# Forward pass of convolution-recurrence, HGRN and latent-attention blocks with MLPs

A Trainium2 kernel in raw Bass, and a series of changes to it. Each change is traced through the code, then its result is given.

The kernel keeps a 512-token activation `X` in SBUF and runs a sequence of mixing, HGRN, latent-attention and MLP blocks over it. The sync engine streams weight chunks into the two slots of `raw`; the scalar engine copies each into `w_hi` and the Pool engine puts the remainder into `w_lo`, so that a product is three float32r matmuls per contraction tile. Each engine has its own program inside one block, with hardware loops over tiles and heads, and the SBUF buffers of later blocks are placed by hand over those of earlier ones. Order between engines, and between most dependent instructions of one engine, comes from counted semaphores such as `lo_done`, `halves` and the MLP's `r`, `t`, `fh`, `fl` and `dn`. Several of these start with a credit, and `at` adds the counts of earlier stages of the same kind.

## The inputs

The reference program's inputs, by name, type and shape:

~~~text
x: float32 [1, 512, 1024]
g_mix: float32 [1, 1024]
w_in: float32 [1, 1024, 7168]
b_in: float32 [1, 7168]
conv_a_w: float32 [1, 31, 1024]
conv_a_b: float32 [1, 1024]
ln_g: float32 [1, 1024]
ln_b: float32 [1, 1024]
w_a_out: float32 [1, 1024, 1024]
conv_b_w: float32 [1, 4, 1536]
conv_b_b: float32 [1, 1536]
w_rg_a: float32 [1, 16, 96, 96]
b_rg_a: float32 [1, 1536]
w_rg_x: float32 [1, 16, 96, 96]
b_rg_x: float32 [1, 1536]
lam: float32 [1, 1536]
w_b_out: float32 [1, 1536, 1024]
w_o: float32 [1, 1024, 1024]
g_mlp: float32 [1, 1024]
w_1: float32 [1, 1024, 4096]
w_2: float32 [1, 4096, 1024]
g_final: float32 [1024]
hgrn_norm_2: float32 [1, 1024]
hgrn_w_q_2: float32 [1, 1024, 1024]
hgrn_w_f_2: float32 [1, 1024, 1024]
hgrn_w_i_2: float32 [1, 1024, 1024]
hgrn_w_g_2: float32 [1, 1024, 1024]
hgrn_g_norm_2: float32 [1, 128]
hgrn_w_o_2: float32 [1, 1024, 1024]
hgrn_lb_logits_2: float32 [2, 1024]
mla_norm_2: float32 [1, 1024]
mla_w_dq_2: float32 [1, 1024, 256]
mla_q_norm_2: float32 [1, 256]
mla_w_uq_2: float32 [1, 256, 3072]
mla_w_o_2: float32 [1, 2048, 1024]
kv_in_norm_2: float32 [1024]
kv_w_dkv_2: float32 [1024, 320]
kv_norm_2: float32 [256]
kv_w_uk_2: float32 [256, 2048]
kv_w_uv_2: float32 [256, 2048]
mlp_norm_2: float32 [2, 1024]
mlp_w_up_2: float32 [2, 1024, 4096]
mlp_w_down_2: float32 [2, 4096, 1024]
final_norm_2: float32 [1024]
~~~

## The kernel

This version passes the check below. Parts that the changes do not touch are left out, as marked.

~~~python
from contextlib import ExitStack
import numpy as np
import concourse.bass as bass
from concourse import mybir
P = 128
T = 512
TB = T // P
D = 1024
KD = D // P
D_RNN = 1536
RT = D_RNN // P
TAPS_A = 31
TAPS_B = 4
HEADS_H = 8
HEADS_M = 16
NOPE, ROPE = 128, 64
LORA = 256
D_FF = 4096
Q_FF = D_FF // 4
SCALE = float(NOPE + ROPE) ** -0.5
LEVELS = (64, 32, 16, 8, 4, 2, 1)
EPS = 1e-6
# ... lines 23 to 25 left out
ALU = mybir.AluOpType
ACT = mybir.ActivationFunctionType
AX = mybir.AxisListType.X
VECTOR_WIDTHS = [
# ... lines 30 to 35 left out
COLUMN = {}
# ... lines 37 to 40 left out
N_COLUMNS = _at
CHUNKS = [("ug", 8), ("xb", 6), ("band", 4), ("saya", 8), ("sb", 4), ("gb", 6), ("bo", 8), ("wo", 4),
          ("mlp0", 32), ("hg", 16), ("hwo", 4), ("mlp1", 32), ("kvq", 4), ("att", 8), ("mwo", 8),
          ("mlp2", 32)]
FIRST = {}
# ... lines 46 to 49 left out
N_CHUNKS = _at
BAND = [(0, 0), (1, 0), (0, 1), (1, 1), (2, 1), (1, 2), (2, 2)]
def build_program(nc, a, out):
    ctx = ExitStack()
    with ctx:
        top = [nc.sbuf_base + (-nc.sbuf_base) % 32]
        def place(name, shape, dt, at=None):
            size = int(np.prod(shape[1:])) * (1 if dt == U8 else 4)
            where = top[0] if at is None else at
            if at is None:
                top[0] += size + (-size) % 32
            return nc.alloc_sbuf_tensor_at(name, list(shape), dt, offset=where), where
        def sem(name):
            return ctx.enter_context(nc.semaphore(name))
# ... lines 64 to 72 left out
        X, _ = place("X", [P, KD, T], F32)
        XH, a_xh = place("XH", [P, KD, T], F32R)
        XL, _ = place("XL", [P, KD, T], F32R)
        S = top[0]
        TILE = T * 4
        x_tm, _ = place("x_tm", [P, TB, D], F32, S)
        CO, _ = place("CO", [P, KD, T], F32, S)
        UH, _ = place("UH", [P, KD, T], F32R, S)
        SBG, _ = place("SBG", [P, KD, T], F32, S)
        at_u = S + KD * TILE
        PAD_A, PAD_B = TAPS_A - 1, 32
        U, _ = place("U", [P, KD, PAD_A + T], F32, at_u)
        UL, _ = place("UL", [P, KD, T], F32R, at_u)
        VA, _ = place("VA", [P, 4, T], F32, at_u + KD * (PAD_A + T) * 4)
        M, _ = place("M", [P, KD, T], F32, at_u + KD * TILE)
        at_g = at_u + 2 * KD * TILE
        XBR, _ = place("XBR", [P, RT, 4 + T], F32, at_g)
        VGH, _ = place("VGH", [P, RT, T], F32R, at_g)
        VH, _ = place("VH", [P, 3, T], F32R, at_g)
        VL, _ = place("VL", [P, 3, T], F32R, at_g + 3 * TILE)
        LR, _ = place("LR", [P, 6, T], F32, at_g + 6 * TILE)
        at_v = at_g + RT * (4 + T) * 4
        V, _ = place("V", [P, RT, T], F32, at_v)
        VGL, _ = place("VGL", [P, RT, T], F32R, at_v)
        at_end = at_v + RT * TILE
        MH, _ = place("MH", [P, KD, T], F32R, S)
        ML, _ = place("ML", [P, KD, T], F32R, at_u)
        FH, _ = place("FH", [P, KD, T], F32R, S)
        FL, _ = place("FL", [P, KD, T], F32R, S + KD * TILE)
        base = S
        OH, _ = place("OH", [P, KD, T], F32R, base)
        OL, _ = place("OL", [P, KD, T], F32R, base + 8 * TILE)
        HQ, _ = place("HQ", [P, 2, T], F32, base + 16 * TILE)
        HK, _ = place("HK", [P, 2, T], F32, base + 18 * TILE)
        HF, _ = place("HF", [P, 2, T], F32, base + 20 * TILE)
        HGATE, _ = place("HGATE", [P, 2, T], F32, base + 22 * TILE)
        HV, _ = place("HV", [P, TB, 256], F32, base + 24 * TILE)
        HE, _ = place("HE", [P, 8, T], F32, base + 26 * TILE)
        HP, _ = place("HP", [P, T], F32, base + 34 * TILE)
        HQD, _ = place("HQD", [P, T], F32, base + 35 * TILE)
        HKD, _ = place("HKD", [P, T], F32, base + 36 * TILE)
        HEB, _ = place("HEB", [P, T], F32, base + 37 * TILE)
        HKT, _ = place("HKT", [P, 3, P], F32, base + 38 * TILE)
        HS, _ = place("HS", [P, 3, P], F32, base + 39 * TILE)
        HSG, _ = place("HSG", [P, 4, T], F32, base + 40 * TILE)
        masks, _ = place("masks", [P, 8, P], U8, base + 44 * TILE)
        reset, _ = place("reset", [P, T], F32, base + 45 * TILE)
        AH, _ = place("AH", [P, HEADS_M, T], F32R, a_xh)
        AL, _ = place("AL", [P, HEADS_M, T], F32R, S)
        base = S + 16 * TILE
        KN, _ = place("KN", [P, 4, T], F32, base)
        QN, _ = place("QN", [P, 4, T], F32, base + 4 * TILE)
        VT, _ = place("VT", [P, TB, 512], F32, base + 8 * TILE)
        PM, _ = place("PM", [P, TB, T], F32, base + 12 * TILE)
        PT, _ = place("PT", [P, TB, T], F32, base + 16 * TILE)
        QR, _ = place("QR", [P, 4, T], F32, base + 20 * TILE)
        KR, _ = place("KR", [P, T], F32, base + 24 * TILE)
# ... lines 130 to 133 left out
        CKH, _ = place("CKH", [P, 2, T], F32R, base + 28 * TILE)
        CKL, _ = place("CKL", [P, 2, T], F32R, base + 30 * TILE)
        CQH, _ = place("CQH", [P, 2, T], F32R, a_tmp)
        CQL, _ = place("CQL", [P, 2, T], F32R, a_tmp + 2 * TILE)
        CK, _ = place("CK", [P, 4, T], F32, S + 8 * TILE)
# ... lines 139 to 141 left out
        ps = ctx.enter_context(nc.psum_tensor("ps", [P, 8, T], F32))
# ... lines 143 to 154 left out
        S_ = {}
        def s_(name):
            if name not in S_:
                S_[name] = sem(name)
            return S_[name]
# ... lines 160 to 166 left out
        def signals(n, what):
            if kind_of[n] == "norm":
                if what in ("hi", "lo"):
                    return 0 if n in ("n_fin0", "n_fin1") else KD
                if n == "n_mla" and what != "t":
                    return 0
                return 1 if what in ("std", "inv") else KD
            if kind_of[n] == "small":
                return 1 if what in ("mean", "std", "inv") else 2
            return {"mlp": {"r": 4 + 32, "t": 32, "fh": 32, "fl": 4 + 32, "dn": 4 + 32}, "sum": {"x": 4 + KD}}[kind_of[n]][what]
        def sig(n, what):
            return s_(kind_of[n] + "_" + what)
        def at(n, what, value):
            stages = kinds[kind_of[n]]
            return sig(n, what), value + sum(signals(m, what) for m in stages[:stages.index(n)])
        def half_at(c, j=1):
            return 2 * c + (5 + j)
        def col(name, k=0, n=1):
            return vec[:, COLUMN[name] + k:COLUMN[name] + k + n]
        def dcol(name, k):
            return vec[:, bass.ds(k + COLUMN[name], 1)]
        def w8(t, s, n):
            v = t[:, s].rearrange("p (k n) -> p k n", k=8)
            return [v[:, k, n * P:(n + 1) * P] for k in range(8)]
        def w1(t, s, kt):
            v = t[:, s, 0:kt * P].rearrange("p (k n) -> p k n", k=kt)
            return [v[:, k] for k in range(kt)]
        class Count:
            def __init__(self, eng, name):
                self.eng, self.sem, self.at = eng, s_(name), 0
            def put(self, instruction):
                instruction.then_inc(self.sem, 1)
                self.at = self.at + 1
                return self.at
            def wait(self, value=None):
                self.eng.wait_ge(self.sem, self.at if value is None else value)
        def norm_act(act, n, ready, split=True, squares=True):
            if squares:
                for k in range(KD):
                    act.wait_ge(*ready(k))
                    if k >= 2:
                        act.wait_ge(*at(n, "mean", k - 1))
                    act.activation(tmp[:, k % 2], X[:, k], ACT.Square).then_inc(sig(n, "sq"), 1)
                act.wait_ge(*at(n, "mean", KD))
                act.activation(rst[:, 0], ps[:, 7], ACT.Sqrt, bias=col("eps"), scale=1.0 / D)\
                    .then_inc(sig(n, "std"), 1)
            if split:
                for k in range(KD):
                    act.wait_ge(*at(n, "t", k + 1))
                    act.activation(XH[:, k], tmp[:, 2 + k % 2], ACT.Copy).then_inc(sig(n, "hi"), 1)
        def norm_pe(pe, n):
            for k in range(KD):
                pe.wait_ge(*at(n, "sq", k + 1))
                pe.matmul(ps[:, 7], ones[:], tmp[:, k % 2], start=k == 0, stop=k == KD - 1)\
                    .then_inc(sig(n, "mean"), 1)
        def norm_dve(dve, n, gain, off=0, split=True, invert=True):
            if invert:
                dve.wait_ge(*at(n, "std", 1))
                dve.reciprocal(rst[:, 1], rst[:, 0]).then_inc(sig(n, "inv"), 1)
                dve.wait_ge(*at(n, "inv", 1))
            for k in range(KD + 1):
                if k < KD:
                    if split and k >= 2:
                        dve.wait_ge(*at(n, "lo", k - 1))
                    dve.scalar_tensor_tensor(tmp[:, 2 + k % 2] if split else X[:, k], X[:, k],
                                             col(gain, off + k), rst[:, 1], ALU.mult, ALU.mult)\
                        .then_inc(sig(n, "t"), 1)
                if split and k >= 1:
                    dve.wait_ge(*at(n, "hi", k))
                    dve.tensor_tensor(XL[:, k - 1], tmp[:, 2 + (k - 1) % 2], XH[:, k - 1].bitcast(F32),
                                      ALU.subtract).then_inc(sig(n, "lo"), 1)
        block = ctx.enter_context(nc.Block())
        @block.sync
        def _(sp):
            sp.dma_start(x_tm[:], a["x"].rearrange("b (t p) d -> p (b t) d", p=P)).then_inc(x_in, 16)
            sp.dma_start(vec[:], a["vectors"]).then_inc(consts_in, 16)
            sp.dma_start(ident[:], a["ident"]).then_inc(consts_in, 16)
            sp.dma_start(ones[:], a["ones"]).then_inc(consts_in, 16)
            def slot_free(c):
                sp.wait_ge(lo_done, c + 1)
            def load8(c, s, w, col0, row0=0):
                slot_free(c)
                v = raw[:, s].rearrange("p (k n) -> p k n", k=8)
                for h in range(2):
                    sp.dma_start(v[:, 4 * h:4 * h + 4],
                                 w[bass.ds(row0 + 512 * h, 512), bass.ds(col0, 256)]
                                 .rearrange("(k p) n -> p k n", p=P)).then_inc(raw_in[s], 16)
            def load1(c, s, w, col0, kt):
                slot_free(c)
                v = raw[:, s, 0:kt * P].rearrange("p (k n) -> p k n", k=kt)
                for h in range(2):
                    sp.dma_start(v[:, h * kt // 2:(h + 1) * kt // 2],
                                 w[h * kt * P // 2:(h + 1) * kt * P // 2, bass.ds(col0, P)]
                                 .rearrange("(k p) n -> p k n", p=P)).then_inc(raw_in[s], 16)
            w_in = a["w_in"]
            c = FIRST["ug"]
            with sp.Fori(0, 4) as i:
                load8(2 * i + c, 0, w_in, i * 256)
                load8(2 * i + c + 1, 1, w_in, i * 256 + D)
            c = FIRST["xb"]
            with sp.Fori(0, 3) as i:
                for s in range(2):
                    load8(2 * i + c + s, s, w_in, i * 512 + 256 * s + 2 * D)
            c = FIRST["band"]
            with sp.Fori(0, 2) as i:
                for s in range(2):
                    slot_free(2 * i + c + s)
                    sp.wait_ge(band_zero, s + 1)
                    n = 0
# ... lines 276 to 285 left out
                                        raw[r % P:r % P + r1 - r, s, b * P + q % P:b * P + q % P + q1 - q],
                                        w[bass.ds(i * 8 + 4 * s + j, 1), r - 96 * j:r1 - 96 * j,
                                          q - 96 * j:q1 - 96 * j].rearrange("h r q -> (h r) q"))\
                                        .then_inc(band_in, 16)
                                    n += 16
                                    q = q1
                                r = r1
                    sp.wait_ge(band_in, i * (2 * n) + n * (s + 1))
                    sp.sem_inc(raw_in[s], 32)
            c = FIRST["saya"]
            with sp.Fori(0, 4) as i:
                load8(2 * i + c, 0, w_in, i * 256 + 2 * D + 2 * D_RNN)
                load8(2 * i + c + 1, 1, a["w_a_out"], i * 256)
            c = FIRST["sb"]
            with sp.Fori(0, 2) as i:
                for s in range(2):
                    load8(2 * i + c + s, s, w_in, i * 512 + 256 * s + 3 * D + 2 * D_RNN)
            c = FIRST["gb"]
            with sp.Fori(0, 3) as i:
                for s in range(2):
                    load8(2 * i + c + s, s, w_in, i * 512 + 256 * s + 2 * D + D_RNN)
            c = FIRST["bo"]
            with sp.Fori(0, 4) as i:
                for s in range(2):
                    load1(2 * i + c + s, s, a["w_b_out"], i * 256 + P * s, RT)
            c = FIRST["wo"]
            with sp.Fori(0, 2) as i:
                for s in range(2):
                    load8(2 * i + c + s, s, a["w_o"], i * 512 + 256 * s)
            def load_mlp(c, up, down):
                with sp.Fori(0, 4) as q:
                    with sp.Fori(0, 2) as i:
                        for s in range(2):
                            load8(8 * q + 2 * i + c + s, s, up, q * Q_FF + i * 512 + 256 * s)
                    with sp.Fori(0, 2) as i:
                        for s in range(2):
                            load8(8 * q + 2 * i + c + 4 + s, s, down, i * 512 + 256 * s, q * Q_FF)
            load_mlp(FIRST["mlp0"], a["w_1"], a["w_2"])
            sp.wait_ge(*at("mlp0", "dn", 4 + 32))
            sp.dma_start(masks[:], a["level_masks"]).then_inc(hconst_in, 16)
            sp.dma_start(reset[:], a["reset"]).then_inc(hconst_in, 16)
            c = FIRST["hg"]
            with sp.Fori(0, 4) as i:
                for n, w in enumerate(("hgrn_w_q_2", "hgrn_w_f_2", "hgrn_w_g_2", "hgrn_w_i_2")):
                    load8(4 * i + c + n, n % 2, a[w], i * 256)
            c = FIRST["hwo"]
            with sp.Fori(0, 2) as i:
                for s in range(2):
                    load8(2 * i + c + s, s, a["hgrn_w_o_2"], i * 512 + 256 * s)
            load_mlp(FIRST["mlp1"], a["mlp_w_up_2"][0], a["mlp_w_down_2"][0])
            sp.wait_ge(*at("mlp1", "dn", 4 + 32))
            sp.dma_start(cos_t[:], a["cos"]).then_inc(mconst_in, 16)
# ... lines 338 to 340 left out
            c = FIRST["kvq"]
            load8(c, 0, a["kv_w_dkv_2"], 0)
            slot_free(c + 1)
            v = raw[:, 1, 0:8 * P].rearrange("p (k n) -> p k n", k=8)
            for h in range(2):
# ... lines 346 to 351 left out
            with sp.Fori(0, 4) as i:
                slot_free(2 * i + c)
                for h, w in enumerate(("kv_w_uk_2", "kv_w_uv_2")):
                    sp.dma_start(raw[:, 0, h * 1024:(h + 1) * 1024].rearrange("p (k n) -> p k n", k=2),
# ... lines 356 to 379 left out
            def split_lo(c, s):
                pool.wait_ge(hi_done, c + 1)
                pool.tensor_tensor(w_lo[:, s], raw[:, s], w_hi[:, s].bitcast(F32), ALU.subtract)\
                    .then_inc(lo_done, 1)
# ... lines 384 to 393 left out
        def _(act):
            def split_hi(c, s):
                act.wait_ge(raw_in[s], 16 * (c - s) + 32)
                act.wait_ge(halves, 2 * c + 2)
                act.activation(w_hi[:, s], raw[:, s], ACT.Copy).then_inc(hi_done, 1)
# ... lines 399 to 514 left out
            def ahead(c, n):
                with act.Fori(0, n) as i:
                    for s in range(2):
                        split_hi(2 * i + c + s + 2, s)
            ahead(FIRST["wo"], 2)
            def mlp_act(n):
                c = FIRST[n]
                act.sem_inc(sig(n, "r"), 4)
                with act.Fori(0, 4) as q:
                    with act.Fori(0, 2) as i:
                        for j in range(4):
                            act.wait_ge(halves, half_at(8 * q + 2 * i + c + j // 2, j % 2))
                            act.wait_ge(*at(n, "fl", 8 * q + 4 * i + j + 1))
                            act.activation(tmp[:, j], ps[:, j], ACT.Relu).then_inc(sig(n, "r"), 1)
                            act.wait_ge(*at(n, "t", 8 * q + 4 * i + j + 1))
                            act.activation(FH[:, bass.ds(4 * i + j, 1)], tmp[:, j:j + 1], ACT.Copy)\
                                .then_inc(sig(n, "fh"), 1)
                            if j % 2:
                                split_hi(8 * q + 2 * i + c + j // 2 + 2, j // 2)
# ... lines 534 to 544 left out
            with act.Fori(0, 4) as i:
# ... lines 546 to 565 left out
                for n in range(2):
# ... lines 567 to 573 left out
                    for l in range(len(LEVELS)):
                        act.wait_ge(s_("h_arg"), 14 * h + 2 * l + 2)
                        act.activation(HE[:, l], HE[:, l], ACT.Exp).then_inc(s_("h_e"), 1)
                    act.wait_ge(s_("h_kt"), 3 * h + 3)
                    act.activation(HKT[:], ps[:, 7, 0:384].rearrange("p (b d) -> p b d", b=3), ACT.Copy)\
# ... lines 579 to 590 left out
            def small_norm_act(n, ready):
                for k in range(2):
                    act.wait_ge(halves, ready[k])
                    act.activation(CK[:, k], ps[:, k], ACT.Copy).then_inc(sig(n, "c"), 1)
                for k in range(2):
                    act.activation(tmp[:, k], ps[:, k], ACT.Square).then_inc(sig(n, "sq"), 1)
                act.wait_ge(*at(n, "mean", 1))
                act.activation(rst[:, 0], ps[:, 7], ACT.Sqrt, bias=col("eps"), scale=1.0 / LORA)\
                    .then_inc(sig(n, "std"), 1)
            small_norm_act("ckv", [half_at(c, 0), half_at(c, 1)])
            split_hi(c + 2, 0)
            for k in range(2):
                act.wait_ge(*at("ckv", "t", k + 1))
                act.activation(CKH[:, k], CK[:, 2 + k], ACT.Copy).then_inc(sig("ckv", "hi"), 1)
            act.wait_ge(halves, half_at(c + 1))
            act.activation(QR[:, 2], ps[:, 2], ACT.Copy).then_inc(s_("kr_raw"), 1)
# ... lines 607 to 611 left out
            for k in range(2):
                act.wait_ge(*at("cq", "t", k + 1))
                act.activation(CQH[:, k], CK[:, 2 + k], ACT.Copy).then_inc(sig("cq", "hi"), 1)
            c = FIRST["att"]
            act.sem_inc(s_("a_exp"), 4)
# ... lines 617 to 632 left out
                def exps(h):
                    for b in range(TB):
                        act.wait_ge(s_("a_nmax"), 16 * i + 4 * h + b + 1)
                        act.wait_ge(s_("a_pt"), 16 * i + 4 * h + b + 1)
                        act.activation(PM[:, b, 0:(b + 1) * P], ps[:, b, 0:(b + 1) * P], ACT.Exp,
                                       bias=small[:, 100 + b:101 + b], scale=SCALE,
                                       accum_out=small[:, 104 + b:105 + b]).then_inc(s_("a_exp"), 1)
                def turned(h):
                    for b in range(TB):
                        act.wait_ge(s_("a_pt"), 16 * i + 4 * h + b + 5)
                        act.wait_ge(s_("a_pv"), 4 * i + h + 1)
                        act.activation(PT[:, 0:b + 1, b * P:(b + 1) * P],
                                       ps[:, 4 + b % 2, 0:(b + 1) * P].rearrange("p (j q) -> p j q", q=P),
                                       ACT.Copy).then_inc(s_("a_ptc"), 1)
                def out_hi(h):
                    act.wait_ge(s_("a_pv"), 4 * i + h + 2)
                    act.activation(AH[:, bass.ds(4 * i + h, 1)], ps[:, 6:7], ACT.Copy).then_inc(s_("ah_done"), 1)
# ... lines 650 to 662 left out
        def _(dve):
# ... lines 664 to 817 left out
            dve.wait_ge(s_("vg_lo"), 2 + RT)
            dve.sem_inc(s_("m_done"), 4)
            dve.sem_inc(s_("yb_evac"), 4)
            c = FIRST["bo"]
            with dve.Fori(0, 2) as i:
# ... lines 823 to 831 left out
                        .then_inc(s_("ml_done"), 1)
            def residual(n, c, per, banks_free):
                xs = sig(n, "x")
                dve.wait_ge(*banks_free)
                dve.sem_inc(xs, 4)
                with dve.Fori(0, 2) as i:
                    for j in range(4):
                        dve.wait_ge(halves, half_at(2 * i + c + j // 2, j % 2) if per == 2 else half_at(4 * i + c + j))
                        dve.tensor_tensor(X[:, bass.ds(4 * i + j, 1)], X[:, bass.ds(4 * i + j, 1)], ps[:, j:j + 1], ALU.add)\
                            .then_inc(xs, 1)
            def mlp_dve(n):
                c = FIRST[n]
                dve.sem_inc(sig(n, "fl"), 4)
                dve.sem_inc(sig(n, "dn"), 4)
                with dve.Fori(0, 4) as q:
                    with dve.Fori(0, 2) as i:
                        for j in range(5):
                            f = 8 * q + 4 * i + j
                            if j < 4:
                                dve.wait_ge(*at(n, "r", f + 5))
                                dve.tensor_tensor(tmp[:, j], tmp[:, j], tmp[:, j], ALU.mult).then_inc(sig(n, "t"), 1)
                            if j >= 1:
                                dve.wait_ge(*at(n, "fh", f))
                                dve.tensor_tensor(FL[:, bass.ds(4 * i + j - 1, 1)], tmp[:, j - 1:j],
                                                  FH[:, bass.ds(4 * i + j - 1, 1)].bitcast(F32), ALU.subtract)\
                                    .then_inc(sig(n, "fl"), 1)
                    with dve.Fori(0, 2) as i:
                        for j in range(4):
                            dve.wait_ge(halves, half_at(8 * q + 2 * i + c + 4 + j // 2, j % 2))
                            dve.tensor_tensor(X[:, bass.ds(4 * i + j, 1)], X[:, bass.ds(4 * i + j, 1)], ps[:, j:j + 1],
                                              ALU.add).then_inc(sig(n, "dn"), 1)
            residual("wo", FIRST["wo"], 2, (s_("yb_evac"), 4 + KD))
            norm_dve(dve, "n_mlp0", "g_mlp")
            mlp_dve("mlp0")
            norm_dve(dve, "n_fin0", "g_final", split=False)
            norm_dve(dve, "n_hg", "hgrn_norm_2")
            dve.tensor_tensor(small[:, 80:88], col("hgrn_lb_logits_2", 0, 8), col("hgrn_lb_logits_2", 8, 8), ALU.subtract)\
                .then_inc(s_("lb_in"), 1)
            dve.wait_ge(s_("lb_done"), 1)
            dve.tensor_scalar(small[:, 112:120], small[:, 88:96], -1.0, 1.0, ALU.mult, ALU.add).then_inc(s_("lb_1m"), 1)
            dve.memset(HP[:], 0.0).then_inc(s_("h_p0"), 1)
            dve.wait_ge(s_("lb_1m"), 1)
            dve.wait_ge(s_("h_p0"), 1)
            dve.wait_ge(hconst_in, 32)
            dve.sem_inc(s_("hq_done"), 2)
            dve.sem_inc(s_("hg_done"), 2)
            dve.sem_inc(s_("ho_done"), 2)
            dve.sem_inc(s_("h_g_free"), 2)
            c = FIRST["hg"]
            with dve.Fori(0, 4) as i:
                for n in range(2):
                    dve.wait_ge(s_("hq_sg"), 2 * i + n + 1)
                    dve.tensor_tensor(HQ[:, n], ps[:, n], HSG[:, n], ALU.mult).then_inc(s_("hq_done"), 1)
                hc = s_("h_f")
                for n in range(2):
                    h = 2 * i + n
                    dve.wait_ge(s_("hf_sg"), h + 1)
# ... lines 889 to 897 left out
                for n in range(2):
# ... lines 899 to 907 left out
                    for l, m in enumerate(LEVELS):
                        bv = b.rearrange("p (g u t) -> p g u t", u=2, t=m)
                        ev = HE[:, l].rearrange("p (g u t) -> p g u t", u=2, t=m)
                        ref = bv[:, :, 0, m - 1:m].to_broadcast([P, T // (2 * m), m])
                        dve.tensor_tensor(ev[:, :, 0], ref, bv[:, :, 0], ALU.subtract).then_inc(s_("h_arg"), 1)
# ... lines 913 to 916 left out
                    dve.tensor_tensor(HKD[:], HKD[:], HK[:, n], ALU.mult).then_inc(s_("h_kd"), 1)
                    for l, m in enumerate(LEVELS):
                        ev = HE[:, l].rearrange("p (g u t) -> p g u t", u=2, t=m)
                        qv = HQ[:, n].rearrange("p (g u t) -> p g u t", u=2, t=m)
                        kv = HK[:, n].rearrange("p (g u t) -> p g u t", u=2, t=m)
                        dve.wait_ge(s_("h_e"), 7 * h + l + 1)
                        dve.tensor_tensor(ev[:, :, 0], ev[:, :, 0], kv[:, :, 0], ALU.mult).then_inc(s_("h_qk"), 1)
                        dve.tensor_tensor(ev[:, :, 1], ev[:, :, 1], qv[:, :, 1], ALU.mult).then_inc(s_("h_qk"), 1)
                    for l in range(len(LEVELS) + 1):
                        dve.wait_ge(s_("h_g"), 8 * h + l + 1)
                        if l:
                            dve.wait_ge(s_("h_g_free"), 8 * h + l + 2)
                        dve.copy_predicated(HP[:].rearrange("p (c t) -> p c t", t=P),
                                            masks[:, l:l + 1].to_broadcast([P, TB, P]),
                                            ps[:, 4 + l % 2].rearrange("p (c t) -> p c t", t=P)).then_inc(s_("h_g_free"), 1)
                    for b_ in range(3):
                        dve.wait_ge(s_("h_st"), 3 * h + b_ + 1)
                        dst = HS[:, b_]
                        if b_ == 0:
                            dve.tensor_copy(dst, ps[:, 7, 384:512]).then_inc(s_("h_s"), 1)
                        else:
                            dve.wait_ge(s_("h_s"), 3 * h + b_)
                            dve.scalar_tensor_tensor(dst, HS[:, b_ - 1], HEB[:, b_ * P + P - 1:b_ * P + P], ps[:, 7, 384:512],
                                                     ALU.mult, ALU.add).then_inc(s_("h_s"), 1)
                    dve.wait_ge(s_("h_std"), h + 1)
# ... lines 942 to 954 left out
            def small_norm_dve(n, gain, hi, lo, inv):
                dve.wait_ge(*at(n, "std", 1))
                dve.reciprocal(inv, rst[:, 0]).then_inc(sig(n, "inv"), 1)
                dve.wait_ge(*at(n, "inv", 1))
                for k in range(2):
                    dve.scalar_tensor_tensor(CK[:, 2 + k], CK[:, k], col(gain, k), inv, ALU.mult, ALU.mult)\
                        .then_inc(sig(n, "t"), 1)
                for k in range(2):
                    dve.wait_ge(*at(n, "hi", k + 1))
                    dve.tensor_tensor(lo[:, k], CK[:, 2 + k], hi[:, k].bitcast(F32), ALU.subtract).then_inc(sig(n, "lo"), 1)
            small_norm_dve("ckv", "kv_norm_2", CKH, CKL, tmp[:, 0])
            dve.wait_ge(mconst_in, 64)
# ... lines 967 to 989 left out
                def row_max(h):
                    for b in range(TB):
                        t = 16 * i + 4 * h + b
                        dg = ps[:, b, b * P:(b + 1) * P]
                        dve.wait_ge(s_("a_qk"), t + 1)
                        dve.tensor_tensor(dg, dg, neg_t[:], ALU.add).then_inc(s_("a_mask"), 1)
                        dve.wait_ge(s_("a_mask"), t + 1)
                        dve.tensor_reduce(small[:, 96 + b:97 + b], ps[:, b, 0:(b + 1) * P], AX, ALU.max)\
                            .then_inc(s_("a_max"), 1)
                        dve.wait_ge(s_("a_max"), t + 1)
                        dve.tensor_scalar(small[:, 100 + b:101 + b], small[:, 96 + b:97 + b], -SCALE, None, ALU.mult)\
                            .then_inc(s_("a_nmax"), 1)
                def scale_rows(h):
                    for b in range(TB):
                        t = 16 * i + 4 * h + b
                        dve.wait_ge(s_("a_exp"), t + 5)
                        dve.reciprocal(small[:, 108 + b:109 + b], small[:, 104 + b:105 + b]).then_inc(s_("a_rs"), 1)
                        dve.wait_ge(s_("a_rs"), t + 1)
                        dve.tensor_scalar(PM[:, b, 0:(b + 1) * P], PM[:, b, 0:(b + 1) * P], small[:, 108 + b:109 + b], None,
                                          ALU.mult).then_inc(s_("a_pm"), 1)
# ... lines 1010 to 1022 left out
        def _(pe):
# ... lines 1024 to 1026 left out
            for k in range(KD):
# ... lines 1028 to 1031 left out
                mm.then_inc(s_("x_turned"), 1)
            def product(dst, his, los, xh, xl, start=True, stop=True):
                n = len(his)
                for k in range(n):
                    pe.matmul(dst, his[k], xh[k], start=start and k == 0, stop=False)
                    pe.matmul(dst, his[k], xl[k], start=False, stop=False)
                    mm = pe.matmul(dst, los[k], xh[k], start=False, stop=stop and k == n - 1)
                return mm
            def product_x(dst, his, los, xh, xl, start=True, stop=True):
                n = len(his)
                for k in range(n):
                    pe.matmul(dst, xh[k], his[k], start=start and k == 0, stop=False)
                    pe.matmul(dst, xh[k], los[k], start=False, stop=False)
                    mm = pe.matmul(dst, xl[k], his[k], start=False, stop=stop and k == n - 1)
                return mm
            def tiles(t, n=KD, first=0):
                return [t[:, first + k] for k in range(n)]
            def chunk_in(c):
                pe.wait_ge(lo_done, c + 3)
            def half8(s, n, bank, xh, xl):
                product(ps[:, bank], w8(w_hi, s, n), w8(w_lo, s, n), tiles(xh), tiles(xl)).then_inc(halves, 1)
            norm_pe(pe, "n_mix")
            pe.wait_ge(*at("n_mix", "lo", KD))
            def plain(c, iters, ev, xh, xl):
                with pe.Fori(0, iters) as i:
                    for j in range(4):
                        if j % 2 == 0:
                            chunk_in(2 * i + c + j // 2)
                        pe.wait_ge(*ev(4 * i + j + 1))
                        half8(j // 2, j % 2, j, xh, xl)
# ... lines 1062 to 1096 left out
            def single(c, kt, ev, xh, xl):
                with pe.Fori(0, 2) as i:
                    for j in range(4):
                        chunk_in(4 * i + c + j)
                        pe.wait_ge(*ev(4 * i + j + 1))
                        h, l = w1(w_hi, j % 2, kt), w1(w_lo, j % 2, kt)
                        n = kt // 2
                        product(ps[:, j], h[:n], l[:n], tiles(xh, n), tiles(xl, n), stop=False).then_inc(halves, 1)
                        product(ps[:, j], h[n:], l[n:], tiles(xh, n, n), tiles(xl, n, n), start=False).then_inc(halves, 1)
            pe.wait_ge(s_("vg_lo"), 2 + RT)
            single(FIRST["bo"], RT, lambda v: (s_("yb_evac"), v), VGH, VGL)
            pe.wait_ge(s_("ml_done"), KD)
            plain(FIRST["wo"], 2, lambda v: at("wo", "x", v), MH, ML)
            def mlp_pe(n):
                c = FIRST[n]
                with pe.Fori(0, 4) as q:
                    with pe.Fori(0, 2) as i:
                        for j in range(4):
                            if j % 2 == 0:
                                chunk_in(8 * q + 2 * i + c + j // 2)
                            pe.wait_ge(*at(n, "dn", 8 * q + j + 1))
                            pe.wait_ge(*at(n, "r", 8 * q + 4 * i + j + 1))
                            half8(j // 2, j % 2, j, XH, XL)
                    pe.wait_ge(*at(n, "fl", 8 * q + 12))
                    with pe.Fori(0, 2) as i:
                        for j in range(4):
                            if j % 2 == 0:
                                chunk_in(8 * q + 2 * i + c + 4 + j // 2)
                            pe.wait_ge(*at(n, "dn", 8 * q + 4 * i + j + 1))
                            half8(j // 2, j % 2, j, FH, FL)
            norm_pe(pe, "n_mlp0")
            pe.wait_ge(*at("n_mlp0", "lo", KD))
            mlp_pe("mlp0")
            norm_pe(pe, "n_fin0")
            norm_pe(pe, "n_hg")
            pe.wait_ge(*at("n_hg", "lo", KD))
            c = FIRST["hg"]
            with pe.Fori(0, 4) as i:
                for n in range(4):
                    chunk_in(4 * i + c + n)
                    for j in range(2):
# ... lines 1138 to 1156 left out
                for n in range(2):
# ... lines 1158 to 1173 left out
                    for b in range(3):
                        if b:
                            pe.wait_ge(s_("h_s"), 3 * h + b)
                        pe.matmul(ps[:, 7, 384:512], HKT[:, b], hv[b], start=True, stop=True).then_inc(s_("h_st"), 1)
                    pe.wait_ge(s_("h_g_free"), 8 * h + 10)
                    pe.wait_ge(s_("h_s"), 3 * h + 3)
# ... lines 1180 to 1185 left out
                    pe.wait_ge(s_("h_sq"), h + 1)
                    pe.matmul(ps[:, 7], ones[:], tmp[:, 0], start=True, stop=True).then_inc(s_("h_mean"), 1)
            pe.wait_ge(s_("ho_done"), 2 + HEADS_H)
            plain(FIRST["hwo"], 2, lambda v: at("hwo", "x", v), OH, OL)
# ... lines 1190 to 1198 left out
            def one_tile(c, s, bank):
                chunk_in(c)
                h, l = w1(w_hi, s, 8), w1(w_lo, s, 8)
                product(ps[:, bank], h[:4], l[:4], tiles(XH, 4), tiles(XL, 4), stop=False).then_inc(halves, 1)
                product(ps[:, bank], h[4:], l[4:], tiles(XH, 4, 4), tiles(XL, 4, 4), start=False).then_inc(halves, 1)
            def small_norm_pe(n):
                for k in range(2):
                    pe.wait_ge(*at(n, "sq", k + 1))
                    mm = pe.matmul(ps[:, 7], ones[:], tmp[:, k], start=k == 0, stop=k == 1)
                mm.then_inc(sig(n, "mean"), 1)
            one_tile(c + 1, 1, 2)
            small_norm_pe("ckv")
            pe.wait_ge(mconst_in, 64)
            pe.wait_ge(s_("kr_raw"), 1)
            pe.matmul(ps[:, 3], swap_t[:], QR[:, 2], start=True, stop=True).then_inc(s_("kr_swap"), 1)
            pe.wait_ge(*at("n_mla", "lo", KD))
            one_tile(c + 2, 0, 0)
# ... lines 1216 to 1221 left out
            with pe.Fori(0, 4) as i:
                def part(t, s, at, k, step, n):
                    return [t[:, s, at + q * step:at + q * step + n] for q in range(k)]
# ... lines 1225 to 1247 left out
                for h in range(2):
                    pe.wait_ge(s_("qr_raw"), 2 * i + h + 1)
                    pe.matmul(ps[:, 6 + h], swap_t[:], QR[:, 2 + h], start=True, stop=True).then_inc(s_("qr_swap"), 1)
                def scores(h):
                    r = slice(ROPE * (h % 2), ROPE * (h % 2) + ROPE)
                    for b in range(TB):
                        n = (b + 1) * P
                        pe.wait_ge(s_("a_exp"), 16 * i + 4 * h + b + 1)
                        pe.matmul(ps[:, b, 0:n], QN[:, h, b * P:n], KN[:, h, 0:n], start=True, stop=False)
                        pe.matmul(ps[:, b, 0:n], QR[r, h // 2, b * P:n], KR[r, 0:n], start=False, stop=True)\
                            .then_inc(s_("a_qk"), 1)
                def turn(h):
                    for b in range(TB):
                        t = 16 * i + 4 * h + b
                        pe.wait_ge(s_("a_pm"), t + 1)
                        pe.wait_ge(s_("a_ptc"), t + 1)
                        for j in range(b + 1):
                            mm = pe.transpose(ps[:, 4 + b % 2, j * P:(j + 1) * P], PM[:, b, j * P:(j + 1) * P], ident[:])
                        mm.then_inc(s_("a_pt"), 1)
                def weigh(h):
                    pe.wait_ge(s_("a_ptc"), 16 * i + 4 * h + 6)
                    pe.wait_ge(s_("al_done"), 4 * i + h + 1)
                    for j in range(TB):
                        mm = pe.matmul(ps[:, 6, j * P:T], VT[:, j, h * P:(h + 1) * P], PT[:, j, j * P:T],
                                       start=j == 0, stop=j == TB - 1)
                    mm.then_inc(s_("a_pv"), 1)
# ... lines 1274 to 1286 left out
            norm_pe(pe, "n_fin1")
            pe.wait_ge(*at("n_fin1", "t", KD))
            for g in range(TB * 2):
                b = g // 2
                if g >= 4:
                    pe.wait_ge(s_("y_out"), g - 3)
                for j in range(4):
                    mm = pe.transpose(ps[:, g % 4, j * P:(j + 1) * P], X[:, 4 * (g % 2) + j, b * P:(b + 1) * P], ident[:])
                mm.then_inc(s_("y_turned"), 1)
def level_masks():
    s, t = np.arange(P)[:, None], np.arange(P)[None, :]
    out = [(s // (2 * m) == t // (2 * m)) & (s % (2 * m) < m) & (t % (2 * m) >= m) for m in LEVELS]
    return np.ascontiguousarray(np.stack(out + [s == t], axis=1).astype(np.uint8))
def rotary():
    half = ROPE // 2
    inv_freq = np.float32(10000.0) ** (-np.arange(half, dtype=np.float32) / np.float32(half))
    ang = (np.arange(T, dtype=np.float32)[:, None] * inv_freq[None, :]).T
    cos, sin = np.cos(ang), np.sin(ang)
    swap = np.zeros((P, P), np.float32)
    swap[np.arange(P), np.arange(P) ^ half] = 1.0
    return np.concatenate([cos] * 4), np.concatenate([-sin, sin] * 2), swap
def constants():
    cos, sin, swap = rotary()
    r = np.ones((P, T), np.float32)
    r[:, ::P] = 0.0
    return {
        "ident": np.eye(P, dtype=np.float32), "ones": np.ones((P, P), np.float32),
        "level_masks": level_masks(), "reset": r, "cos": cos, "sin": sin, "swap": swap,
        "neg": np.triu(np.full((P, P), -1e30, np.float32), 1),
    }
def pack_vectors(inputs):
    cols = []
    for name, n in VECTOR_WIDTHS:
        if name == "eps":
            v = np.full((P, 1), EPS, np.float32)
        elif name in ("conv_a_w", "conv_b_w"):
            w = np.asarray(inputs[name])[0]
            v = w.reshape(w.shape[0], -1, P).transpose(2, 1, 0).reshape(P, n)
        else:
            v = np.asarray(inputs[name]).reshape(n, P).T
        cols.append(v)
    return np.ascontiguousarray(np.concatenate(cols, axis=1))
WEIGHTS = ["w_in", "w_a_out", "w_rg_a", "w_rg_x", "w_b_out", "w_o", "w_1", "w_2", "hgrn_w_q_2", "hgrn_w_f_2",
           "hgrn_w_i_2", "hgrn_w_g_2", "hgrn_w_o_2", "mla_w_dq_2", "mla_w_uq_2", "mla_w_o_2"]
PLAIN = ["x", "kv_w_dkv_2", "kv_w_uk_2", "kv_w_uv_2", "mlp_w_up_2", "mlp_w_down_2"]
def kernel(**inputs):
# ... lines 1333 to 1339 left out
    for name, v in arrays.items():
        sent[f"in_{name}"] = v
        ap = nc.dram_tensor(f"in_{name}", v.shape, mybir.dt.from_np(v.dtype), kind="ExternalInput").ap()
        aps[name] = ap[0] if name in WEIGHTS else ap
    out = nc.dram_tensor("out_0", (1, T, D), F32, kind="ExternalOutput").ap()
# ... lines 1345 to 1348 left out
~~~

## The check

Each version is built for the chip and then run in the instruction-level simulator with its race detector on. The run must end, and the outputs must be finite and agree with the reference within bounds. A version can fail by a data race (a PSUM bank conflict among them), a semaphore race, a deadlock, NaN or inf, wrong values, a read of memory that it has not written, or a refusal by the build. The simulator fills memory that was never written with NaN and refuses most reads of bytes that still belong to an earlier tile.

## Change 1, to the kernel above

This one passes the check and is taken as given; a later change starts from it.

~~~diff
--- before.py
+++ after.py
@@ -244,8 +244,9 @@
             sp.dma_start(ones[:], a["ones"]).then_inc(consts_in, 16)
             def slot_free(c):
                 sp.wait_ge(lo_done, c + 1)
-            def load8(c, s, w, col0, row0=0):
-                slot_free(c)
+            def load8(c, s, w, col0, row0=0, waited=False):
+                if not waited:
+                    slot_free(c)
                 v = raw[:, s].rearrange("p (k n) -> p k n", k=8)
                 for h in range(2):
                     sp.dma_start(v[:, 4 * h:4 * h + 4],
~~~

## Change 2, on top of change 1

~~~diff
--- before.py
+++ after.py
@@ -296,7 +296,9 @@
             c = FIRST["saya"]
             with sp.Fori(0, 4) as i:
                 load8(2 * i + c, 0, w_in, i * 256 + 2 * D + 2 * D_RNN)
-                load8(2 * i + c + 1, 1, a["w_a_out"], i * 256)
+                slot_free(2 * i + c + 1)
+                sp.sem_inc(s_("w_a_slot"), 1)
+                load8(2 * i + c + 1, 1, a["w_a_out"], i * 256, waited=True)
             c = FIRST["sb"]
             with sp.Fori(0, 2) as i:
                 for s in range(2):
@@ -323,7 +325,7 @@
                             load8(8 * q + 2 * i + c + 4 + s, s, down, i * 512 + 256 * s, q * Q_FF)
             load_mlp(FIRST["mlp0"], a["w_1"], a["w_2"])
             sp.wait_ge(*at("mlp0", "dn", 4 + 32))
-            sp.dma_start(masks[:], a["level_masks"]).then_inc(hconst_in, 16)
+            sp.dma_start(HE[:, 0:2], a["level_masks"]).then_inc(hconst_in, 16)
             sp.dma_start(reset[:], a["reset"]).then_inc(hconst_in, 16)
             c = FIRST["hg"]
             with sp.Fori(0, 4) as i:
@@ -874,6 +876,9 @@
             dve.wait_ge(s_("lb_1m"), 1)
             dve.wait_ge(s_("h_p0"), 1)
             dve.wait_ge(hconst_in, 32)
+            dve.tensor_copy(masks[:].rearrange("p l t -> p (l t)"), HE[:, 0:2].rearrange("p l t -> p (l t)"))\
+                .then_inc(s_("masks_done"), 1)
+            dve.wait_ge(s_("masks_done"), 1)
             dve.sem_inc(s_("hq_done"), 2)
             dve.sem_inc(s_("hg_done"), 2)
             dve.sem_inc(s_("ho_done"), 2)
@@ -927,6 +932,7 @@
                         dve.wait_ge(s_("h_g"), 8 * h + l + 1)
                         if l:
                             dve.wait_ge(s_("h_g_free"), 8 * h + l + 2)
+                        dve.sem_inc(s_("h_g_seen"), 1)
                         dve.copy_predicated(HP[:].rearrange("p (c t) -> p c t", t=P),
                                             masks[:, l:l + 1].to_broadcast([P, TB, P]),
                                             ps[:, 4 + l % 2].rearrange("p (c t) -> p c t", t=P)).then_inc(s_("h_g_free"), 1)
@@ -1123,6 +1129,7 @@
                         for j in range(4):
                             if j % 2 == 0:
                                 chunk_in(8 * q + 2 * i + c + 4 + j // 2)
+                            pe.wait_ge(*at(n, "fl", 8 * q + 12))
                             pe.wait_ge(*at(n, "dn", 8 * q + 4 * i + j + 1))
                             half8(j // 2, j % 2, j, FH, FL)
             norm_pe(pe, "n_mlp0")
@@ -1297,7 +1304,7 @@
 def level_masks():
     s, t = np.arange(P)[:, None], np.arange(P)[None, :]
     out = [(s // (2 * m) == t // (2 * m)) & (s % (2 * m) < m) & (t % (2 * m) >= m) for m in LEVELS]
-    return np.ascontiguousarray(np.stack(out + [s == t], axis=1).astype(np.uint8))
+    return np.ascontiguousarray(np.stack(out + [s == t], axis=1).astype(np.float32).reshape(P, 2, T))
 def rotary():
     half = ROPE // 2
     inv_freq = np.float32(10000.0) ** (-np.arange(half, dtype=np.float32) / np.float32(half))
~~~

The level masks become float32, arrive in `HE[:, 0:2]` and are copied into `masks`; `w_a_out` loads call `slot_free` outside `load8`, two `sem_inc` calls appear, and `mlp_pe` waits on `fl` per product too. Two things are to be checked: whether `HE[:, 0:2]` holds the complete masks until the `tensor_copy` reads them, and whether `lo_done` is waited on before each `w_a_out` DMA into `raw[:, 1]`.

`HE[:, 0:2]` covers `S + 26 * TILE` to `S + 28 * TILE`, inside `VGH`. Its DMA follows `sp.wait_ge(*at("mlp0", "dn", 4 + 32))`, so the last product of `mlp0` is finished; the Trainium skill's TensorE page says matmuls complete in program order, so the earlier `single(FIRST["bo"], ...)` has read `VGH`. Source and target are both float32 `[128, 2, 512]`. `hconst_in` reaches 32 only when both 16-count DMAs have landed. The copy moves 1024 flat values, and `masks_done` is waited on before the vector engine writes its `ev` views of `HE`; `Exp` waits on `h_arg`, which those writes raise. The masks are whole when read.

`slot_free(2 * i + c + 1)` waits for `lo_done` at `2 * i + c + 2` on the queue that then issues the DMAs, and `waited=True` drops only a repeat of it. `chunk_in` counts chunk `c` as `c + 3`, so this value means that slot 1's previous chunk has been split.

The `fl` wait inside the down loop repeats a value already passed, so it cannot block.

Verdict: it passes the check.

Result: the version passed the check.

## Change 3, on top of change 2

~~~diff
--- before.py
+++ after.py
@@ -1124,7 +1124,6 @@
                             pe.wait_ge(*at(n, "dn", 8 * q + j + 1))
                             pe.wait_ge(*at(n, "r", 8 * q + 4 * i + j + 1))
                             half8(j // 2, j % 2, j, XH, XL)
-                    pe.wait_ge(*at(n, "fl", 8 * q + 12))
                     with pe.Fori(0, 2) as i:
                         for j in range(4):
                             if j % 2 == 0:
~~~

The wait on `fl` ahead of the second inner loop of `mlp_pe` is removed, and the wait on the same value inside that loop stays. Two things are to be checked: whether every `half8` on `FH` and `FL` follows the last writes of both for that `q`, and whether each bank `ps[:, j]` has been read by the `Relu` activation before a down product overwrites it.

`mlp_dve` credits `fl` with 4 and adds one per `FL` tile, eight for each `q`. The value `8 * q + 12` is 4 + 8(q + 1), so it is reached only when all eight `FL` tiles of this `q` are written. Each subtraction first waits for `fh` at `f`, the count that includes its own `FH` tile, so all eight `FH` tiles are written too. The remaining wait precedes `half8` in every pass over `j`, and between the loop's start and that wait there is only `chunk_in`. No read of `FH` or `FL` can come before it.

A `Relu` reads `ps[:, j]` and raises `r`. The square waits for `r` at `f + 5`, the copy to `FH` waits for `t`, and the subtraction waits for `fh`. A full `fl` count therefore includes all eight `Relu` reads of this `q`.

For a bank reused by a later down product, `dn` at `8 * q + 4 * i + j + 1`, with its credit of 4, means that the previous down product in bank `j` has been added to `X`.

Verdict: it passes the check.

Result: the version passed the check.

## Change 4, on top of change 2

~~~diff
--- before.py
+++ after.py
@@ -296,9 +296,7 @@
             c = FIRST["saya"]
             with sp.Fori(0, 4) as i:
                 load8(2 * i + c, 0, w_in, i * 256 + 2 * D + 2 * D_RNN)
-                slot_free(2 * i + c + 1)
-                sp.sem_inc(s_("w_a_slot"), 1)
-                load8(2 * i + c + 1, 1, a["w_a_out"], i * 256, waited=True)
+                load8(2 * i + c + 1, 1, a["w_a_out"], i * 256)
             c = FIRST["sb"]
             with sp.Fori(0, 2) as i:
                 for s in range(2):
@@ -932,7 +930,6 @@
                         dve.wait_ge(s_("h_g"), 8 * h + l + 1)
                         if l:
                             dve.wait_ge(s_("h_g_free"), 8 * h + l + 2)
-                        dve.sem_inc(s_("h_g_seen"), 1)
                         dve.copy_predicated(HP[:].rearrange("p (c t) -> p c t", t=P),
                                             masks[:, l:l + 1].to_broadcast([P, TB, P]),
                                             ps[:, 4 + l % 2].rearrange("p (c t) -> p c t", t=P)).then_inc(s_("h_g_free"), 1)
@@ -1124,7 +1121,6 @@
                             pe.wait_ge(*at(n, "dn", 8 * q + j + 1))
                             pe.wait_ge(*at(n, "r", 8 * q + 4 * i + j + 1))
                             half8(j // 2, j % 2, j, XH, XL)
-                    pe.wait_ge(*at(n, "fl", 8 * q + 12))
                     with pe.Fori(0, 2) as i:
                         for j in range(4):
                             if j % 2 == 0:
~~~

The `w_a_out` load returns to the wait inside `load8`, the increments of `w_a_slot` and `h_g_seen` go, and `mlp_pe` keeps only its in-loop wait on `fl`. Two things are to be checked: whether that wait orders every `half8` on `FH` and `FL` after their writes, and whether each `w_a_out` DMA into `raw[:, 1]` still follows the wait on `lo_done`.

The wait on `fl` at `8 * q + 12` stands in each pass over `j`, directly ahead of the `dn` wait and of `half8(j // 2, j % 2, j, FH, FL)`. With the credit of 4, it asks for 8(q + 1) subtractions, which is every `FL` tile of this `q`. A subtraction of tile `4 * i + j - 1` waits for `fh` at `8 * q + 4 * i + j`, the count that includes its `FH` tile. The `fl` increments come in the vector engine's first inner loop and need none of this `q`'s down products, so the tensor engine is not waiting on work that stands behind the wait. Each `half8` follows both writes.

`load8(2 * i + c + 1, 1, a["w_a_out"], i * 256)` leaves `waited` at `False`, so `slot_free` waits for `lo_done` at `2 * i + c + 2` before either DMA is issued. In the numbering of `chunk_in`, that is the split of chunk `2 * i + c - 1`, which held slot 1 before.

`copy_predicated` keeps its waits on `h_g` and `h_g_free`, and `masks` is still filled behind `masks_done`.

Verdict: it passes the check.

Result: the version passed the check.

## Change 5, to the kernel above

~~~diff
--- before.py
+++ after.py
@@ -1117,7 +1117,6 @@
                             pe.wait_ge(*at(n, "dn", 8 * q + j + 1))
                             pe.wait_ge(*at(n, "r", 8 * q + 4 * i + j + 1))
                             half8(j // 2, j % 2, j, XH, XL)
-                    pe.wait_ge(*at(n, "fl", 8 * q + 12))
                     with pe.Fori(0, 2) as i:
                         for j in range(4):
                             if j % 2 == 0:
~~~

The wait on `fl` between the two inner loops of `mlp_pe` is removed. Two things are to be checked: whether each `half8` on `FH` and `FL` runs after the writes of every tile it reads for that `q`, and whether each bank `ps[:, j]` has been read by the `Relu` activation before a down product overwrites it.

Each down `half8` multiplies all eight tiles of `FH` and `FL`. What now stands before the first one is `chunk_in(8 * q + c + 4)` and a `dn` wait that concerns the bank. `lo_done` for that chunk needs `hi_done`, raised by the `split_hi` that `mlp_act` issues at `i = 1`, `j = 1`, after the copy of `FH` tile 5. That copy waited for `t` at `8 * q + 6`, the square of tile 5.

The vector engine's second trip runs square 4, square 5, and then the subtraction into `FL` tile 4. The chain ends at square 5, so it covers `FL` tiles 0 to 3 and no more. In `product`, at `k = 4`, the matmul with `xl[k]` reads `FL[:, 4]` with nothing ordering it after that subtraction. In `mlp0` this already happens at `q = 0`.

The banks are safe. The same chain contains the `Relu` reads of banks 0 and 1, and `chunk_in(8 * q + c + 5)` follows the `split_hi` after tile 7, hence those of banks 2 and 3. The `FL` read remains unordered.

Verdict: it fails with a data race.

Result: the version failed with a data race.

~~~text
RaceCondition: Single-core race (core 0)
READ(FL_79) without proper synchronization with prior op WRITE(FL_79) which is DVE instruction #617, but this READ is only synchronized with DVE instructions through #616.
Prior Instruction I-5693 : DVE TensorTensor out=[dt.float32r@FL_79_set:R[DVE_tmp_5700][[4096, 128], [1, 512]]] in=[dt.float32@tmp_56_set:[[2048, 128], [1, 512]], dt.float32@FH_78_set:R[DVE_tmp_5698][[4096, 128], [1, 512]]] op=AluOpType.subtract  update:S[mlp_fl]++1
Current Instruction I-8447 :  PE Matmult out=[dt.float32@ps_set:[[4096, 128], [1, 512]]] in=[dt.float32r@FL_79_set+2048:[[4096, 128], [1, 512]], dt.float32r@w_hi_50_set+1024:[[4096, 128], [1, 128]]] start_tensor_calc=False stop_tensor_calc=False tile_size=(128, 128) tile_position=(0, 0) 
~~~
